# A change to a kernel

A Trainium2 kernel in Tile. Each change is traced through the code before it is run; then its result is given, and at the end why.

## The inputs

From the reference program:

~~~python
D_MODEL = 2048
BATCH = 1
SEQ = 256
DEPTH = 2
D_FF = 4 * D_MODEL
NORM_EPS = 1e-6
MLA_HEADS = 8
MLA_Q_RANK = 512
MLA_KV_RANK = 512
MLA_NOPE_DIM = 128
MLA_ROPE_DIM = 64
MLA_V_DIM = 128
ROPE_THETA = 10000.0
Q_BLOCK = 128
MOBA_HEADS = 8
MOBA_HEAD_DIM = 128
MOBA_BLOCK = 256
MOBA_TOPK = 3
MOBA_Q_CHUNK = 16
DIL_WINDOWS = (128, 512, 2048)
DIL_RATES = (1, 4, 16)
N_DIL = 3
DIL_HEADS_PER_GROUP = 4
DIL_HEAD_DIM = 128
SWA_Q_HEADS = 16
SWA_KV_HEADS = 2
SWA_HEAD_DIM = 64
SWA_WINDOW = 128
BAND = 128
EVEN_IN = MLA_Q_RANK + MLA_KV_RANK + MLA_ROPE_DIM + 3 * MOBA_HEADS * MOBA_HEAD_DIM
EVEN_OUT = MLA_HEADS * MLA_V_DIM + MOBA_HEADS * MOBA_HEAD_DIM
ODD_IN = 3 * N_DIL * DIL_HEADS_PER_GROUP * DIL_HEAD_DIM + (SWA_Q_HEADS + 2 * SWA_KV_HEADS) * SWA_HEAD_DIM
ODD_OUT = DIL_HEADS_PER_GROUP * DIL_HEAD_DIM + SWA_Q_HEADS * SWA_HEAD_DIM
kernel_name = "hybrid_mla_moba_dilated_swa_trunk"
_drawn_inputs = setup_inputs
def setup_inputs(seed: int = 0) -> dict:
    key = jax.random.key(seed)
    ks = jax.random.split(key, 15)
    n_even = (DEPTH + 1) // 2
    n_odd = DEPTH // 2
    f32 = jnp.float32
    def w(k, shape, fan_in):
        return jax.random.normal(k, shape, f32) * fan_in ** -0.5
    def gain(k, shape):
        return 1.0 + 0.05 * jax.random.normal(k, shape, f32)
    return {
        "x": jax.random.normal(ks[0], (BATCH, SEQ, D_MODEL), f32),
        "attn_norm": gain(ks[1], (DEPTH, D_MODEL)),
        "mlp_norm": gain(ks[2], (DEPTH, D_MODEL)),
        "w_up": w(ks[3], (DEPTH, D_MODEL, D_FF), D_MODEL),
        "w_down": w(ks[4], (DEPTH, D_FF, D_MODEL), D_FF),
        "ev_w_in": w(ks[5], (n_even, D_MODEL, EVEN_IN), D_MODEL),
        "ev_q_norm": gain(ks[6], (n_even, MLA_Q_RANK)),
        "ev_w_uq": w(ks[7], (n_even, MLA_Q_RANK, MLA_HEADS * (MLA_NOPE_DIM + MLA_ROPE_DIM)), MLA_Q_RANK),
        "ev_kv_norm": gain(ks[8], (n_even, MLA_KV_RANK)),
        "ev_w_ukv": w(ks[9], (n_even, MLA_KV_RANK, MLA_HEADS * (MLA_NOPE_DIM + MLA_V_DIM)), MLA_KV_RANK),
        "ev_w_out": w(ks[10], (n_even, EVEN_OUT, D_MODEL), EVEN_OUT),
        "od_w_in": w(ks[11], (n_odd, D_MODEL, ODD_IN), D_MODEL),
        "od_sinks": 0.5 * jax.random.normal(ks[12], (n_odd, SWA_Q_HEADS), f32),
        "od_w_out": w(ks[13], (n_odd, ODD_OUT, D_MODEL), ODD_OUT),
        "final_norm": gain(ks[14], (D_MODEL,)),
    }
def setup_inputs(seed=0):
    import zlib
    import numpy as np
    out = dict(_drawn_inputs(seed))
    spreads = {}
    factors = {'ev_q_norm': 8.0, 'ev_kv_norm': 5.621, 'od_sinks': 10.608}
    for name, (base, spread) in spreads.items():
        noise = np.random.default_rng([zlib.crc32(name.encode()), seed]).standard_normal(out[name].shape)
        drawn = base * np.exp(spread * noise) if base else spread * noise
        out[name] = __import__('jax').numpy.asarray(drawn.astype(out[name].dtype))
    for name, factor in factors.items():
        out[name] = (out[name] * factor).astype(out[name].dtype)
    return out
~~~

## The kernel

This version passes the check below. Parts that the changes do not touch are left out, as marked.

~~~python
import math
from contextlib import ExitStack
import numpy as np
import concourse.bass as bass
import concourse.tile as tile
from concourse import mybir
# ... lines 7 to 12 stand in the diff
P = 128
T = 256
D = 2048
KT = D // P
FF = 8192
# ... lines 18 to 26 stand in the diff
    def __init__(self, budget):
# ... lines 28 to 46 stand in the diff
            while job in self.jobs and job[1] <= self.t:
                if job[2] and used and used + job[2] > self.budget:
                    break
                used += job[2]
                self.step(job)
        self.t += 1
# ... lines 53 to 67 stand in the diff
    tmp = ctx.enter_context(tc.tile_pool(name="tmp", bufs=1))
    psum = ctx.enter_context(tc.tile_pool(name="psum", bufs=1, space=bass.MemoryType.PSUM))
# ... lines 70 to 75 stand in the diff
    mm = nc.tensor.matmul
    def f32(ap):
        return ap.bitcast(F32)
    def side():
        return psum.tile([P, 2, 512], F32, name="side", bufs=2)
    def temp():
        return tmp.tile([P, 2, T], F32, name="t", bufs=3)
    def split_into(dst, src, scale=1.0):
# ... lines 84 to 121 stand in the diff
        if b == 0:
            act(acc, xT[b], AF.Square)
        else:
            t = temp()
            act(t, xT[b], AF.Square)
# ... lines 127 to 129 left out
    def sum_squares(acc, ms, size):
        ps = side()
        for tok in range(2):
            mm(ps[:, 0, tok:tok + 1], acc[:, 0, tok * P:(tok + 1) * P], ones[:, 0:1], start=True, stop=True)
        nc.vector.tensor_scalar(ms, ps[:, 0, 0:2], 1.0 / size, EPS, op0=OP.mult, op1=OP.add)
    def broadcast(r, rB):
        ps = side()
        for tok in range(2):
# ... lines 138 to 147 stand in the diff
        else:
            nc.gpsimd.tensor_tensor(r, ms, mhalf, op=OP.pow)
        st["r"] = r
        yield 1, 0.3
        rB = res.tile([P, T], F32, name="rB", bufs=2)
# ... lines 153 to 161 stand in the diff
        if b == 7:
            start_norm(power)
    def x_done(b, g0, power):
        if b == 0:
            new_phase()
        jobs.spawn(x_job(b, g0, power), keys=[("xs", st["n"], b)])
        jobs.step(jobs.owner[("xs", st["n"], b)])
# ... lines 169 to 181 stand in the diff
        return res_
    def evac(ps, dst, scale=None, rB=None):
        t = temp()
        act(t, ps[:, :, T:], AF.Copy, scale=1.0 if scale is None else scale)
        o = dst if rB is None else t
        if scale is None:
            tt(o, ps[:, :, 0:T], t, op=OP.add)
        else:
            stt(o, ps[:, :, 0:T], scale, t, op0=OP.mult, op1=OP.add)
        if rB is not None:
            tt(dst, t, rB[:, None, :].to_broadcast([P, 2, T]), op=OP.mult)
    def scores(pairs, dist, cs, u):
        ps = side()
# ... lines 195 to 209 left out
    def normalise(u, rl):
        for h in range(2):
            nc.vector.tensor_scalar(u[:, h, 0:P], u[:, h, 0:P], rl[:, 0, h:h + 1], None, op0=OP.mult)
            nc.vector.tensor_scalar(u[:, h, P:], u[:, h, P:], rl[:, 1, h:h + 1], None, op0=OP.mult)
    def transpose_p(u, pT):
        ps = side()
        for h in range(2):
            for i in range(3):
# ... lines 218 to 223 stand in the diff
        scores(pairs, dist, cs, u)
        neg_max(u, nm)
        if sink is not None:
            nsk = sink.unsqueeze(1).to_broadcast([P, 2, 2])
            tt(nm, nm, nsk, op=OP.min)
# ... lines 229 to 232 left out
        if sink is not None:
            act(e, e, AF.Exp)
        yield 1, 0
        if sink is not None:
            tt(l, l, e, op=OP.add)
# ... lines 238 to 247 stand in the diff
            o = ps[:, 0, (h % n) * T:(h % n + 1) * T]
            mm(o, v(h, 0), pT[:, h, 0:T], start=(n == 2 or h == 0), stop=False)
            mm(o[:, P:T], v(h, 1), pT[:, h, T:3 * P], start=False, stop=(n == 2 or h == 1))
        split_into(dst, ps[:, 0, 0:n * T].rearrange("p (n t) -> p n t", t=T))
        for k in keys:
            jobs.done.add(k)
    stream = []
# ... lines 255 to 265 stand in the diff
        ps = block.ps
# ... lines 267 to 273 stand in the diff
            m = block.mov(kt)
            if block.kind == "N":
                for tok in range(2):
                    o = ps[:, tok, 0:T]
                    xh, xl = m[:, tok * P:(tok + 1) * P], m[:, T + tok * P:T + (tok + 1) * P]
# ... lines 279 to 289 left out
        if block.count == block.total:
            block.done(ps)
    def even_mixer():
        g_attn, g_mlp = 0, 32
        pool_ctx = ExitStack()
        E = {}
# ... lines 296 to 301 stand in the diff
            nc.gpsimd.dma_start(dist, c_dist[:, 0:2])
            E["kA"] = pool.tile([P, T], F32, name="kA")
# ... lines 304 to 333 stand in the diff
            rB = tmp.tile([P, T], F32, name="lrB", bufs=1)
            broadcast(r, rB)
            for b in range(2):
                lat = E[name, b]
                for j in range(2):
# ... lines 339 to 341 left out
                ls = E[name, "s", b] = pool.tile([P, 2, 2 * T], F32R, name=f"{name}s{b}")
                split_into(ls, lat)
            jobs.done.add(name)
        def lat_mov(name):
            def m(kt):
# ... lines 347 to 372 stand in the diff
                mm(ps[:, 0, j * T:(j + 1) * T], perm, src[:, j], start=True, stop=True)
            b = temp()
            cosB = E["rope"][:, 0:1].to_broadcast([P, n, T])
            sinB = E["rope"][:, 1:2].to_broadcast([P, n, T])
            tt(b[:, 0:n], ps[:, 0, 0:n * T].rearrange("p (n t) -> p n t", t=T), sinB, op=OP.mult)
# ... lines 378 to 380 left out
        def kpe_done(ps):
# ... lines 382 to 387 left out
            def job():
                rotate(kp, 1, [(slice(0, 64), E["kA"][0:64].unsqueeze(1)),
                               (slice(64, 128), E["kB"][64:128].unsqueeze(1))])
                jobs.done.add("kpe")
# ... lines 392 to 398 stand in the diff
        def dst(i):
            if oT[i] is None:
                oT[i] = E["pool"].tile([P, 2, 2 * T], F32R, name=f"oT{i}")
            return oT[i]
        def moba(pr):
# ... lines 404 to 424 stand in the diff
                    Block("N", w_chunks(ev_w_in, c0 + 2048, kk), mov, dv)]
        uq = ev_w_uq.rearrange("(k p) (h c) -> p k h c", p=P, c=192)
        ukv = ev_w_ukv.rearrange("(k p) (h c) -> p k h c", p=P, c=256)
        kl = list(range(4))
        def cut(view, h0, n, a, b):
            def load(raw):
                rv = raw.rearrange("p (k h c) -> p k h c", h=n, c=b - a)
                for h in range(n):
                    nc.sync.dma_start(rv[:, :, h], view[:, :, h0 + h, a:b])
            return [(load, kl)]
        def mla_rope(r):
            def done(ps):
                qp = E["qp", r] = E["pool"].tile([P, 2, T], F32, name="qp", bufs=2)
                evac(ps, qp, scale=sc_a)
                def job():
                    rotate(qp, 2, [(slice(0, 128), qp)])
                    jobs.done.add(("qp", r))
                    yield 1, 0
                jobs.spawn(job(), keys=[("qp", r)], delay=2, pe=0.9)
            return Block("T", cut(uq, 4 * r, 4, 128, 192), lat_mov("latq"), done)
# ... lines 445 to 466 stand in the diff
        B = [b for pr in range(4) for b in moba(pr)]
        A = [mla(pr) for pr in range(4)]
# ... lines 469 to 484 stand in the diff
                tt(xT[b], ps[:, :, 0:T], xT[b], op=OP.add)
                tt(xT[b], ps[:, :, T:], xT[b], op=OP.add)
                x_done(b, g0, 1)
            return f
        blocks = [Block("T", chunks(b * T), mov, done(b)) for b in range(8)]
# ... lines 490 to 496 left out
    def odd_mixer():
        g_mlp = 48
        n0 = 3
        pool_ctx = ExitStack()
        E = {}
        mov = xs_of(n0)
        kk = list(range(KT))
        def open_pool():
            pool = E["pool"] = pool_ctx.enter_context(tc.tile_pool(name="odd", bufs=1, reuse_waits="tile"))
            dist = E["dist"] = pool.tile([P, 4, 3 * P], F32, name="odist")
# ... lines 507 to 518 left out
        oD = [None] * 8
# ... lines 520 to 537 left out
        def swa(i):
            view = od_w_in.rearrange("(k p) c -> p k c", p=P)
            chunks = []
            for a in range(0, KT, 4):
                def load(raw, a=a):
                    rv = raw.rearrange("p (k v c) -> p k v c", v=2, c=P)
                    for v in range(2):
# ... lines 545 to 562 stand in the diff
                evac(ps, q, scale=0.125, rB=st["rB"])
                need("skv")
                for h in range(2):
                    j = 2 * i + h
                    oD[j] = E["pool"].tile([P, 1, 2 * T], F32R, name=f"oD{j}")
# ... lines 568 to 577 stand in the diff
        sc = 128.0 ** -0.5
        def dil(sp):
            S = {"n": 0}
            blocks = []
            def tile_(name, shape, bufs):
                return E["pool"].tile(shape, F32, name=name, bufs=bufs)
            def dq(g):
                def done(ps):
                    if g == 0:
                        S["mg"] = tile_("mg", [P, 2, 2, 3], 2)
                    S["q", g] = tile_("dqk", [P, 2, T], 4)
                    evac(ps, S["q", g], scale=sc, rB=st["rB"])
                return done
            def dk(g):
                def done(ps):
                    k = S["k", g] = tile_("dqk", [P, 2, T], 4)
                    evac(ps, k, rB=st["rB"])
                    jobs.spawn(score_job(g), keys=[("ds", sp, g)], delay=2, pe=1.3)
                    if g == 2:
                        jobs.spawn(soft_job(), keys=[("dp", sp)], delay=3)
# ... lines 598 to 627 left out
            def dv(g):
                def done(ps):
                    v = S["v", g] = tile_("qd", [P, 2, T], 4)
                    for tok in range(2):
                        act(v[:, tok], ps[:, tok, 0:T], AF.Copy, scale=st["r"][:, tok:tok + 1])
                    if g == 2:
                        jobs.spawn(pv_job(), keys=[("oc", sp)], delay=1, pe=2.6)
                return done
# ... lines 636 to 663 left out
                def load(raw, a=a):
                    rv = raw.rearrange("p (k c) -> p k c", c=T)
                    for v in range(2):
                        r0 = 512 + 512 * v + 64 * a
                        nc.sync.dma_start(rv[64 * v:64 * v + 64],
                                          od_w_out[r0:r0 + 256].rearrange("(k p) c -> p k c", p=64)[:, :, c0:c0 + T])
# ... lines 670 to 679 left out
    def mlp(layer, last):
        n0 = 2 + 2 * layer
        mov = xs_of(n0)
        g_next = 16
        pool_ctx = ExitStack()
        E = {}
        def open_pool():
            E["pool"] = pool_ctx.enter_context(tc.tile_pool(name=f"mlp{layer}", bufs=1, reuse_waits="tile"))
            if last:
                fn = E["fn"] = E["pool"].tile([P, D], F32, name="fn")
                nc.gpsimd.dma_start(fn, final_norm.unsqueeze(0).to_broadcast([P, D]))
        NGRP = 2
        W = FF // NGRP
# ... lines 693 to 696 left out
            def f(ps):
                r = E["pool"].tile([P, 2, T], F32, name="hr", bufs=3)
                t = temp()
                act(t, ps[:, :, T:], AF.Copy)
                tt(t, ps[:, :, 0:T], t, op=OP.add)
                stt(r, t, 0.0, t, op0=OP.max, op1=OP.mult)
                def job():
                    h = hs[grp, b] = E["pool"].tile([P, 2, 2 * T], F32R, name=f"h{b}")
                    split_into(h, r)
                    jobs.done.add(("h", layer, grp, b))
                    yield 1, 0
                jobs.spawn(job(), keys=[("h", layer, grp, b)], delay=1)
            return f
        def down_done(grp, b):
            def f(ps):
# ... lines 712 to 715 left out
                rB = E.setdefault("rB", st["rB"])
# ... lines 717 to 724 left out
        for grp in range(NGRP):
            for b in range(nb):
                add(Block("T", w_chunks(up, grp * W + b * T, list(range(KT))), mov, up_done(grp, b)))
            def h_mov(kt, grp=grp):
                need(("h", layer, grp, kt // 2))
# ... lines 730 to 843 stand in the diff
_INS = ["x", "attn_norm", "mlp_norm", "w_up", "w_down", "ev_w_in", "ev_q_norm", "ev_w_uq", "ev_kv_norm",
# ... lines 845 to 854 stand in the diff
    cos, sin = np.cos(ang), np.sin(ang)
    rope = np.stack([np.concatenate([cos] * 4), np.concatenate([-sin, sin] * 2)], 1).astype(np.float32)
    q, k = np.arange(P)[:, None], np.arange(P)[None, :]
    d = np.concatenate([q - k, P + q - k, q - k], 1)
    ok = [d >= 0, d >= 0, (d >= 0) & (d < 128), (d >= 0) & (d <= 128),
# ... lines 860 to 866 stand in the diff
    nc = bacc.Bacc("TRN2", target_bir_lowering=False, num_devices=1)
    arrays, args = {}, []
    consts = _constants()
    for name in _INS + list(consts):
# ... lines 871 to 874 left out
        args.append(nc.dram_tensor(name, a.shape, mybir.dt.from_np(a.dtype), kind="ExternalInput").ap())
# ... lines 876 to 880 left out
~~~

## The check

Each version is built for the chip and then run in the instruction-level simulator with its race detector on. The run must end, and the outputs must be finite and agree with the reference within bounds. A version can fail by a data race, a semaphore race, a deadlock, NaN or inf, wrong values, a read of memory that it has not written, or a refusal by the build. The simulator fills memory that was never written with NaN and refuses most reads of bytes that still belong to an earlier tile. Tile gives a tile its slot at its first write; tiles of one tag take their slots in the order in which the code first writes them, while other ready work may be reordered; a deadlock over slots is found when the kernel is built. The race detector takes semaphore waits and drains, with what follows from them, as order. Queue order serves between TensorE's matmuls and transposes, except in the row-tile case below; on another engine it does not order a compute instruction's write after an earlier compute instruction's read, whatever the distance. It also counts as data races, when nothing orders them, two engines on one PSUM bank and 32-partition quadrant, reads included; two matmuls from different row tiles of one tiling mode into one bank and quadrant; and two Pool instructions in which different Q7 cores both read or both write the same 16 partitions, the cores being counted from each operand's start partition. A wait on an engine's compute instruction covers its earlier compute instructions. Most reads of SBUF or PSUM bytes last written under another tensor's name are refused, padding included.

## Change 1, to the kernel above

~~~diff
--- before.py
+++ after.py
@@ -7,6 +7,7 @@
 from concourse._compat import with_exitstack
 F32 = mybir.dt.float32
 F32R = mybir.dt.float32r
+BF16 = mybir.dt.bfloat16
 AF = mybir.ActivationFunctionType
 OP = mybir.AluOpType
 X = mybir.AxisListType.X
@@ -18,9 +19,6 @@
 EPS = 1e-6
 BIG = 1e37
 RAW_BUFS, HI_BUFS, LO_BUFS = 5, 5, 4
-LO_AHEAD = LO_BUFS - 1
-HI_AHEAD = HI_BUFS - 1
-LOAD_AHEAD = RAW_BUFS + LO_AHEAD - 1
 def slopes(n):
     return [float(2.0 ** (-8.0 * (i + 1) / n)) for i in range(n)]
 class Jobs:
@@ -28,19 +26,26 @@
         self.t, self.budget = 0, budget
         self.jobs, self.done, self.owner = [], set(), {}
     def spawn(self, gen, keys=(), delay=0, pe=0.0):
-        job = [gen, self.t + delay, pe]
+        job = [gen, self.t + delay, pe, False]
         self.jobs.append(job)
         for k in keys:
             self.owner[k] = job
     def step(self, job):
+        job[3] = True
         try:
             delay, pe = next(job[0])
             job[1], job[2] = self.t + delay, pe
         except StopIteration:
             self.jobs.remove(job)
+        job[3] = False
     def need(self, key):
         while key not in self.done:
-            self.step(self.owner[key])
+            last = self.owner[key]
+            for job in list(self.jobs):
+                if job in self.jobs and not job[3]:
+                    self.step(job)
+                if job is last or key in self.done:
+                    break
     def tick(self):
         used = 0.0
         for job in list(self.jobs):
@@ -53,15 +58,24 @@
     def drain(self):
         while self.jobs:
             self.step(self.jobs[0])
+class Ring:
+    def __init__(self, jobs, bufs):
+        self.jobs, self.bufs, self.keys = jobs, bufs, []
+    def full(self):
+        return len(self.keys) >= self.bufs and self.keys[-self.bufs] not in self.jobs.done
+    def take(self, key):
+        if self.full():
+            self.jobs.need(self.keys[-self.bufs])
+        self.keys.append(key)
 class Block:
-    def __init__(self, kind, chunks, mov, done, split=None, pre=None):
+    def __init__(self, kind, chunks, mov, done, views=None):
         self.kind, self.chunks, self.mov, self.done = kind, chunks, mov, done
-        self.split, self.pre = split, pre
+        self.views = views
         self.total = sum(len(c[1]) for c in chunks)
         self.count, self.ps = 0, None
 @with_exitstack
 def trunk(ctx, tc, x, attn_norm, mlp_norm, w_up, w_down, ev_w_in, ev_q_norm, ev_w_uq, ev_kv_norm,
-          ev_w_ukv, ev_w_out, od_w_in, od_sinks, od_w_out, final_norm, c_misc, c_rope, c_dist, out):
+          ev_w_ukv, ev_w_out, od_w_in, od_sinks, od_w_out, final_norm, c_perm, c_rope, c_dist, out):
     nc = tc.nc
     wts = ctx.enter_context(tc.tile_pool(name="wts", bufs=1))
     res = ctx.enter_context(tc.tile_pool(name="res", bufs=1))
@@ -70,6 +84,7 @@
     ctx.enter_context(tc.manual_schedule())
     jobs = Jobs(1.7)
     need = jobs.need
+    ring_u, ring_p, ring_qkv = Ring(jobs, 2), Ring(jobs, 2), Ring(jobs, 8)
     act = nc.scalar.activation
     tt = nc.vector.tensor_tensor
     stt = nc.vector.scalar_tensor_tensor
@@ -84,38 +99,53 @@
         act(dst[:, :, 0:T], src, AF.Copy, scale=scale)
         tt(dst[:, :, T:], src, f32(dst[:, :, 0:T]), op=OP.subtract)
     xr = x.rearrange("b (t p) d -> p (b t) d", p=P)
-    x_stack = ExitStack()
-    xin_pool = x_stack.enter_context(tc.tile_pool(name="xin", bufs=1, reuse_waits="tile"))
+    xr = x.rearrange("b (t p) d -> p (b t) d", p=P)
     xin = []
-    for b in range(8):
-        xin.append(xin_pool.tile([P, 2, T], F32, name=f"xin{b}"))
-    misc = res.tile([P, 3, P], F32, name="misc")
-    nc.scalar.dma_start(misc, c_misc)
-    ident, perm, ones = misc[:, 0], misc[:, 1], misc[:, 2]
     NG = 72
-    grow = xin_pool.tile([NG, P], F32, name="grow")
-    nc.scalar.dma_start(grow[0:32], attn_norm.rearrange("l (k p) -> (l k) p", p=P))
-    nc.gpsimd.dma_start(grow[32:64], mlp_norm.rearrange("l (k p) -> (l k) p", p=P))
-    nc.gpsimd.dma_start(grow[64:68], ev_q_norm.rearrange("l (k p) -> (l k) p", p=P))
-    nc.gpsimd.dma_start(grow[68:72], ev_kv_norm.rearrange("l (k p) -> (l k) p", p=P))
-    for b in range(8):
+    gT = res.tile([P, NG], F32, name="gT")
+    g_both = tmp.tile([P, 2, P], F32, name="t", bufs=3)
+    g_first, g_rest = g_both[0:16, 0], g_both[0:56, 1]
+    rows = "l (k p) -> (l k) p"
+    nc.scalar.dma_start(g_first, attn_norm[0:1].rearrange(rows, p=P))
+    jp = tmp.tile([P, P], mybir.dt.int32, name="t", bufs=3)
+    nc.gpsimd.iota(jp, pattern=[[1, P]], base=0, channel_multiplier=-1)
+    misc = res.tile([P, 2, P], F32, name="misc")
+    ident, perm = misc[:, 0], misc[:, 1]
+    warm = tmp.tile([P, 512], BF16, name="t", bufs=3)
+    nc.vector.memset(warm, 0.0)
+    ones = res.tile([P, 2], F32, name="ones")
+    nc.vector.memset(ones, 1.0)
+    nc.vector.tensor_scalar(ident, jp, 0.0, None, op0=OP.is_equal)
+    nc.gpsimd.dma_start(g_rest[0:16], attn_norm[1:2].rearrange(rows, p=P))
+    nc.gpsimd.dma_start(g_rest[16:48], mlp_norm.rearrange(rows, p=P))
+    nc.gpsimd.dma_start(g_rest[48:52], ev_q_norm.rearrange(rows, p=P))
+    nc.gpsimd.dma_start(g_rest[52:56], ev_kv_norm.rearrange(rows, p=P))
+    nc.gpsimd.dma_start(perm, c_perm)
+    def keep_warm(n):
+        ps = side()
+        for _ in range(n):
+            mm(ps[:, 0], warm[:, 0:P], warm, start=True, stop=True)
+    def load_x(b):
         nc.sync.dma_start(xin[b], xr[:, :, b * T:(b + 1) * T])
+    def gains(src, n, c):
+        ps = side()
+        nc.tensor.transpose(ps[:, 0, 0:n], src, ident[0:n, 0:n])
+        nc.vector.tensor_copy(gT[:, c:c + n], ps[:, 0, 0:n])
     mhalf = res.tile([P, 2], F32, name="mhalf")
     nc.vector.memset(mhalf, -0.5)
     xT = [res.tile([P, 2, T], F32, name=f"xT{b}") for b in range(8)]
+    xs_all = res.tile([P, KT, 2 * T], F32R, name="xs")
     st = {}
     def new_phase():
-        st["xs"] = [None] * 8
         st["acc"] = res.tile([P, 2, T], F32, name="acc", bufs=1)
         st["n"] = st.get("n", 0) + 1
     def make_xs(b, g0):
-        n, acc, xs_list = st["n"], st["acc"], st["xs"]
-        xs = xs_list[b] = res.tile([P, 2, 2 * T], F32R, name=f"xs{b}")
+        xs = xs_all[:, 2 * b:2 * b + 2]
         for j in range(2):
             g = gT[:, g0 + 2 * b + j:g0 + 2 * b + j + 1]
             act(xs[:, j, 0:T], xT[b][:, j], AF.Copy, scale=g)
             stt(xs[:, j, T:], xT[b][:, j], g, f32(xs[:, j, 0:T]), op0=OP.mult, op1=OP.subtract)
-        jobs.done.add(("xs", n, b))
+        jobs.done.add(("xs", st["n"], b))
         squares(b)
     def squares(b):
         acc = st["acc"]
@@ -138,10 +168,13 @@
             nc.tensor.transpose(ps[:, 0, tok * P:(tok + 1) * P],
                                 r[:, tok:tok + 1].to_broadcast([P, P]), ident)
         act(rB, ps[:, 0, 0:T], AF.Copy)
-    def norm_job(n, power):
+    def norm_job(n, power, fill_ms=None):
         acc = st["acc"]
         ms = tmp.tile([P, 2], F32, name="ms", bufs=2)
-        sum_squares(acc, ms, D)
+        if fill_ms is None:
+            sum_squares(acc, ms, D)
+        else:
+            fill_ms(ms)
         r = res.tile([P, 2], F32, name="r", bufs=2)
         if power == 1:
             nc.vector.reciprocal(r, ms)
@@ -153,9 +186,9 @@
         broadcast(r, rB)
         st["rB"] = rB
         jobs.done.add(("rB", n))
-    def start_norm(power):
+    def start_norm(power, fill_ms=None):
         n = st["n"]
-        jobs.spawn(norm_job(n, power), keys=[("rB", n)], delay=2, pe=0.6)
+        jobs.spawn(norm_job(n, power, fill_ms), keys=[("rB", n)], delay=2, pe=0.6)
     def x_job(b, g0, power):
         yield 1, 0
         make_xs(b, g0)
@@ -169,13 +202,15 @@
     def xs_of(n):
         def mov(kt):
             need(("xs", n, kt // 2))
-            return st["xs"][kt // 2][:, kt % 2]
+            return xs_all[:, kt]
         return mov
-    def w_chunks(w, c0, kts, per=4):
+    def w_chunks(w, c0, kts, sizes=None):
         view = w.rearrange("(k p) c -> p k c", p=P)
         res_ = []
-        for i in range(0, len(kts), per):
-            ks = kts[i:i + per]
+        i = 0
+        for size in sizes or [4] * (len(kts) // 4):
+            ks = kts[i:i + size]
+            i += size
             def load(raw, a=ks[0], n=len(ks)):
                 nc.sync.dma_start(raw.rearrange("p (k c) -> p k c", c=T)[:, 0:n], view[:, a:a + n, c0:c0 + T])
             res_.append((load, ks))
@@ -218,6 +253,10 @@
                 nc.tensor.transpose(ps[:, h, i * P:(i + 1) * P], u[:, h, i * P:(i + 1) * P], ident)
         act(pT, ps[:, :, 0:3 * P], AF.Copy)
     def att_job(pool, pairs, dist, cs, v, dst, keys, cost, sink=None):
+        me = keys[0]
+        while ring_u.full():
+            yield 1, cost
+        ring_u.take(("u", me))
         u = pool.tile([P, 2, 3 * P], F32, name="u", bufs=2)
         nm = pool.tile([P, 2, 2], F32, name="nm", bufs=3)
         l = pool.tile([P, 2, 2], F32, name="l", bufs=3)
@@ -238,10 +277,17 @@
         rl = pool.tile([P, 2, 2], F32, name="rl", bufs=3)
         nc.vector.reciprocal(rl, l)
         normalise(u, rl)
-        yield 1, 0.7
+        yield 2, 0.7
+        while ring_p.full():
+            yield 1, 0.7
+        ring_p.take(me)
         pT = pool.tile([P, 2, 3 * P], F32, name="pT", bufs=2)
         transpose_p(u, pT)
-        yield 1, 1.3
+        jobs.done.add(("u", me))
+        yield 2, 1.3
+        while not v:
+            yield 1, 1.3
+        v = v[0]
         ps = side()
         n = dst.shape[1]
         for h in range(2):
@@ -255,11 +301,6 @@
     def add(block):
         for i in range(len(block.chunks)):
             stream.append((block, i))
-    def hook(f):
-        stream.append((None, f))
-    def default_split(raw, hi, lo):
-        yield lambda: act(hi, raw, AF.Copy)
-        yield lambda: tt(lo, raw, f32(hi), op=OP.subtract)
     def consume(block, i, hi, lo):
         if block.ps is None:
             block.ps = psum.tile([P, 2, 512], F32, name="mm", bufs=2)
@@ -267,7 +308,17 @@
         w = P if block.kind == "K" else T
         hi = hi.rearrange("p (k c) -> p k c", c=w)
         lo = lo.rearrange("p (k c) -> p k c", c=w)
-        for n, kt in enumerate(block.chunks[i][1]):
+        kts = block.chunks[i][1]
+        if block.kind == "last" and block.count + len(kts) == block.total:
+            for j in range(2):
+                c = slice(j * P, (j + 1) * P)
+                for n, kt in enumerate(kts):
+                    m = block.mov(kt)
+                    mm(ps[:, j, 0:T], lo[:, n, c], m[:, 0:T], start=False, stop=False)
+                    mm(ps[:, j], hi[:, n, c], m, start=False, stop=(n == len(kts) - 1))
+            block.done(ps)
+            return
+        for n, kt in enumerate(kts):
             first = block.count == 0
             block.count += 1
             last = block.count == block.total
@@ -296,6 +347,9 @@
         phase = {}
         def open_pool():
             pool = E["pool"] = pool_ctx.enter_context(tc.tile_pool(name="even", bufs=1, reuse_waits="tile"))
+            xin.extend(pool.tile([P, 2, T], F32, name=f"oT{b}") for b in range(8))
+        def load_consts():
+            pool = E["pool"]
             rope = E["rope"] = pool.tile([P, 2, T], F32, name="rope")
             nc.gpsimd.dma_start(rope, c_rope)
             dist = E["dist"] = pool.tile([P, 2, 3 * P], F32, name="dist")
@@ -304,30 +358,38 @@
             E["kB"] = pool.tile([P, T], F32, name="kB")
             nc.gpsimd.memset(E["kA"][64:128], 0.0)
             nc.gpsimd.memset(E["kB"][0:64], 0.0)
-        def qkv():
+        def qkv(key):
+            ring_qkv.take(key)
             return E["pool"].tile([P, 2, T], F32, name="qkv", bufs=8)
         n0 = 1
         mov = xs_of(n0)
         def lat_done(name, b, g0):
             def done(ps):
-                need(("rB", n0))
-                lat = E[name, b] = qkv()
-                evac(ps, lat, rB=st["rB"])
+                lat = E[name, b] = qkv(name)
+                evac(ps, lat)
+                if b == 1:
+                    jobs.spawn(lat_job(name, g0), keys=[name], delay=2)
+            return done
+        def lat_job(name, g0):
+            pool = E["pool"]
+            while not jobs.done >= ({("rB", n0)} if name == "latq" else {("rB", n0), "latq sums"}):
+                yield 1, 0
+            acc = E["pool"].tile([P, 2, T], F32, name="lacc", bufs=1)
+            for b in range(2):
+                lat = E[name, b]
+                tt(lat, lat, st["rB"][:, None, :].to_broadcast([P, 2, T]), op=OP.mult)
                 if b == 0:
-                    acc = E[name, "acc"] = E["pool"].tile([P, 2, T], F32, name="lacc", bufs=1)
                     act(acc, lat, AF.Square)
                 else:
                     t = temp()
                     act(t, lat, AF.Square)
-                    acc = E[name, "acc"]
                     tt(acc, acc, t, op=OP.add)
                     tt(acc[:, 0], acc[:, 0], acc[:, 1], op=OP.add)
-                    jobs.spawn(lat_job(name, g0), keys=[name], delay=2, pe=0.6)
-            return done
-        def lat_job(name, g0):
-            pool = E["pool"]
+                yield 1, 0
+            yield 1, 0.6
             ms = tmp.tile([P, 2], F32, name="ms", bufs=2)
-            sum_squares(E[name, "acc"], ms, 512)
+            sum_squares(acc, ms, 512)
+            jobs.done.add(name + " sums")
             r = tmp.tile([P, 2], F32, name="lr", bufs=2)
             nc.gpsimd.tensor_tensor(r, ms, mhalf, op=OP.pow)
             yield 1, 0.3
@@ -347,26 +409,21 @@
                 need(name)
                 return E[name, "s", kt // 2][:, kt % 2]
             return m
-        for name, c0, g0 in (("latq", 0, 64), ("latkv", 512, 68)):
-            for b in range(2):
-                add(Block("T", w_chunks(ev_w_in, c0 + b * T, list(range(KT))), mov,
-                          lat_done(name, b, g0), pre=None))
+        lat_blocks = [Block("T", w_chunks(ev_w_in, c0 + b * T, list(range(KT)), sizes), mov, lat_done(name, b, g0))
+                      for name, c0, g0, sizes in (("latq", 0, 64, [2, 2, 4, 4, 4]), ("latkv", 512, 68, None))
+                      for b in range(2)]
+        for i in range(5):
+            stream.extend((b, i) for b in lat_blocks[0:2])
+        add(lat_blocks[2])
+        add(lat_blocks[3])
         def kpe_load(a):
             view = ev_w_in.rearrange("(k p) c -> p k c", p=P)
             return lambda raw: nc.sync.dma_start(
                 raw.rearrange("p (k c) -> p k c", c=64)[:, 0:8], view[:, a:a + 8, 1024:1088])
-        def kpe_split(raw, hi, lo):
+        def kpe_views(dst, raw):
             rv = raw[:, 0:512].rearrange("p (k c) -> p k c", c=64)
-            hv = hi.rearrange("p (k d c) -> p k d c", d=2, c=64)
-            lv = lo.rearrange("p (k d c) -> p k d c", d=2, c=64)
-            def f():
-                for d in range(2):
-                    act(hv[:, :, d], rv, AF.Copy)
-            def g():
-                for d in range(2):
-                    tt(lv[:, :, d], rv, f32(hv[:, :, d]), op=OP.subtract)
-            yield f
-            yield g
+            dv = dst.rearrange("p (k d c) -> p k d c", d=2, c=64)
+            return [(dv[:, :, d], rv) for d in range(2)]
         def rotate(src, n, outs):
             ps = side()
             for j in range(n):
@@ -392,7 +449,7 @@
                 yield 1, 0
             jobs.spawn(job(), keys=["kpe"], delay=2, pe=0.5)
         add(Block("K", [(kpe_load(0), list(range(8))), (kpe_load(8), list(range(8, 16)))], mov, kpe_done,
-                  split=kpe_split))
+                  views=kpe_views))
         sc_b, sc_a = 128.0 ** -0.5, 192.0 ** -0.5
         sl8 = slopes(8)
         oT = [None] * 8
@@ -404,21 +461,20 @@
             c0 = 1088 + pr * T
             S = {}
             def dq(ps):
-                S["q"] = qkv()
+                S["q"] = qkv(("eo", 4 + pr))
                 evac(ps, S["q"], scale=sc_b, rB=st["rB"])
             def dk(ps):
-                S["k"] = qkv()
-                evac(ps, S["k"], rB=st["rB"])
+                k = qkv(("eo", 4 + pr))
+                evac(ps, k, rB=st["rB"])
+                q, S["v"], i = S["q"], [], 4 + pr
+                jobs.spawn(att_job(E["pool"], [[(q[:, h], k[:, h])] for h in range(2)], E["dist"][:, 0],
+                                   [-sl8[2 * pr + h] for h in range(2)], S["v"], dst(i), [("eo", i)], 1.3),
+                           keys=[("eo", i)], delay=2, pe=1.3)
             def dv(ps):
-                v = S["v"] = qkv()
+                v = qkv(("eo", 4 + pr))
                 for tok in range(2):
                     act(v[:, tok], ps[:, tok, 0:T], AF.Copy, scale=st["r"][:, tok:tok + 1])
-                q, k = S["q"], S["k"]
-                i = 4 + pr
-                jobs.spawn(att_job(E["pool"], [[(q[:, h], k[:, h])] for h in range(2)], E["dist"][:, 0],
-                                   [-sl8[2 * pr + h] for h in range(2)],
-                                   lambda h, kb: v[:, kb, h * P:(h + 1) * P], dst(i), [("eo", i)], 1.3),
-                           keys=[("eo", i)], delay=1, pe=1.3)
+                S["v"].append(lambda h, kb: v[:, kb, h * P:(h + 1) * P])
             kk = list(range(KT))
             return [Block("T", w_chunks(ev_w_in, c0, kk), mov, dq),
                     Block("T", w_chunks(ev_w_in, c0 + 1024, kk), mov, dk),
@@ -445,22 +501,22 @@
         def mla(pr):
             S = {}
             def dq(ps):
-                S["q"] = qkv()
+                S["q"] = qkv(("eo", pr))
                 evac(ps, S["q"], scale=sc_a)
             def dk(ps):
-                S["k"] = qkv()
-                evac(ps, S["k"])
-            def dv(ps):
-                v = S["v"] = qkv()
-                act(v, ps[:, :, 0:T], AF.Copy)
+                k = qkv(("eo", pr))
+                evac(ps, k)
                 need("kpe")
                 need(("qp", pr // 2))
-                q, k, qp = S["q"], S["k"], E["qp", pr // 2][:, pr % 2]
+                q, qp, S["v"] = S["q"], E["qp", pr // 2][:, pr % 2], []
                 jobs.spawn(att_job(E["pool"], [[(q[:, 0], k[:, 0]), (qp, E["kA"])],
                                                [(q[:, 1], k[:, 1]), (qp, E["kB"])]], E["dist"][:, 1],
-                                   [-1.0, -1.0], lambda h, kb: v[:, kb, h * P:(h + 1) * P],
-                                   dst(pr), [("eo", pr)], 2.6),
-                           keys=[("eo", pr)], delay=1, pe=2.6)
+                                   [-1.0, -1.0], S["v"], dst(pr), [("eo", pr)], 2.6),
+                           keys=[("eo", pr)], delay=2, pe=2.6)
+            def dv(ps):
+                v = qkv(("eo", pr))
+                act(v, ps[:, :, 0:T], AF.Copy)
+                S["v"].append(lambda h, kb: v[:, kb, h * P:(h + 1) * P])
             return [Block("T", cut(uq, 2 * pr, 2, 0, 128), lat_mov("latq"), dq),
                     Block("T", cut(ukv, 2 * pr, 2, 0, 128), lat_mov("latkv"), dk),
                     Block("N", cut(ukv, 2 * pr, 2, 128, 256), lat_mov("latkv"), dv)]
@@ -469,16 +525,14 @@
         A = [mla_rope(0)] + A[0] + A[1] + [mla_rope(1)] + A[2] + A[3]
         for i, b in enumerate(B):
             add(b)
-            if 1 <= i < 11 and A:
+            for _ in range((i < 11) + (i in (3, 5, 7))):
                 add(A.pop(0))
-                if i >= 7 and A:
-                    add(A.pop(0))
         assert not A
         def o_mov(kt):
             need(("eo", kt // 2))
             return oT[kt // 2][:, kt % 2]
         out_proj(ev_w_out, lambda c0: w_chunks(ev_w_out, c0, list(range(KT))), o_mov, g_mlp)
-        return open_pool, pool_ctx.close
+        return open_pool, pool_ctx.close, load_consts
     def out_proj(w, chunks, mov, g0):
         def done(b):
             def f(ps):
@@ -545,18 +599,10 @@
                         c0 = 4608 + 512 * v + P * i
                         nc.sync.dma_start(rv[:, :, v], view[:, a:a + 4, c0:c0 + P])
                 chunks.append((load, kk[a:a + 4]))
-            def split(raw, hi, lo):
+            def views(dst, raw):
                 rv = raw.rearrange("p (k v h c) -> p k v h c", k=4, v=2, h=2)
-                hv = hi.rearrange("p (k h v c) -> p k h v c", k=4, v=2, h=2)
-                lv = lo.rearrange("p (k h v c) -> p k h v c", k=4, v=2, h=2)
-                def f():
-                    for h in range(2):
-                        act(hv[:, :, h], rv[:, :, :, h], AF.Copy)
-                def g():
-                    for h in range(2):
-                        tt(lv[:, :, h], rv[:, :, :, h], f32(hv[:, :, h]), op=OP.subtract)
-                yield f
-                yield g
+                dv = dst.rearrange("p (k h v c) -> p k h v c", k=4, v=2, h=2)
+                return [(dv[:, :, h], rv[:, :, :, h]) for h in range(2)]
             def done(ps):
                 need(("rB", n0))
                 q = E["pool"].tile([P, 2, T], F32, name="qd", bufs=4)
@@ -568,10 +614,10 @@
                     vs = (E["vA"], E["vB"])
                     jobs.spawn(att_job(E["pool"], [[(q[:, h], E["kA"])], [(q[:, h], E["kB"])]],
                                        E["dist"][:, 0], [-sl16[j], -sl16[j + 8]],
-                                       lambda hh, kb: vs[hh][:, kb], oD[j], [("od", j)], 1.3,
+                                       [lambda hh, kb: vs[hh][:, kb]], oD[j], [("od", j)], 1.3,
                                        sink=E["nsk"][:, j::8]),
                                keys=[("od", j)], delay=2, pe=1.3)
-            return Block("T", chunks, mov, done, split=split)
+            return Block("T", chunks, mov, done, views=views)
         for i in range(4):
             add(swa(i))
         sl12 = slopes(12)
@@ -730,114 +776,179 @@
                 return hs[grp, kt // 2][:, kt % 2]
             wd = down[grp * W:(grp + 1) * W]
             for b in range(8):
-                add(Block("T", w_chunks(wd, b * T, list(range(W // P))), h_mov, down_done(grp, b)))
+                final = last and grp == NGRP - 1 and b == 7
+                add(Block("last" if final else "T", w_chunks(wd, b * T, list(range(W // P))), h_mov,
+                          (lambda ps: last_block(E, ps)) if final else down_done(grp, b)))
         return open_pool, pool_ctx.close
     def final_block(E, b):
         if b == 0:
             new_phase()
-            st["o"] = []
+            st["o"] = res.tile([P, 2, D], F32, name="xs")
         def job():
             yield 2, 0.5
             squares(b)
+            if b == 6:
+                acc = st["acc"]
+                tt(acc[:, 0], acc[:, 0], acc[:, 1], op=OP.add)
             ps = side()
-            o = res.tile([P, 2, T], F32, name=f"xs{b}")
-            st["o"].append(o)
             pv = ps[:, 0].rearrange("p (t c) -> p t c", c=T)
             for tok in range(2):
                 for j in range(2):
                     nc.tensor.transpose(pv[:, tok, j * P:(j + 1) * P], xT[b][:, j, tok * P:(tok + 1) * P], ident)
             fn = E["fn"][:, b * T:(b + 1) * T]
-            tt(o, pv, fn[:, None, :].to_broadcast([P, 2, T]), op=OP.mult)
-            if b == 7:
-                finish()
+            tt(st["o"][:, :, b * T:(b + 1) * T], pv, fn[:, None, :].to_broadcast([P, 2, T]), op=OP.mult)
         jobs.spawn(job())
         jobs.step(jobs.jobs[-1])
-    def finish():
+    def last_block(E, ps):
+        jobs.drain()
+        o, acc, xl = st["o"], st["acc"], xT[7]
+        t, sq = temp(), temp()
+        for j in range(2):
+            act(t[:, j], ps[:, j, T:], AF.Copy)
+        for j in range(2):
+            tt(t[:, j], ps[:, j, 0:T], t[:, j], op=OP.add)
+            tt(t[:, j], t[:, j], E["rB"], op=OP.mult)
+            tt(xl[:, j], xl[:, j], t[:, j], op=OP.add)
+            act(sq[:, j], xl[:, j], AF.Square)
+        sums, turn = side(), side()
+        def add_up(a, first, last):
+            for tok in range(2):
+                mm(sums[:, tok, 0:1], a[:, tok * P:(tok + 1) * P], ones[:, 0:1], start=first, stop=last)
+        def turn_out(j):
+            for tok in range(2):
+                nc.tensor.transpose(turn[:, j, tok * P:(tok + 1) * P], xl[:, j, tok * P:(tok + 1) * P], ident)
+            c0 = 7 * T + j * P
+            tt(o[:, :, c0:c0 + P], turn[:, j, 0:T].rearrange("p (t c) -> p t c", c=P),
+               E["fn"][:, None, c0:c0 + P].to_broadcast([P, 2, P]), op=OP.mult)
+        add_up(acc[:, 0], True, False)
+        turn_out(0)
+        add_up(sq[:, 0], False, False)
+        add_up(sq[:, 1], False, True)
         ms = tmp.tile([P, 2], F32, name="ms", bufs=2)
-        sum_squares(st["acc"], ms, D)
+        nc.vector.tensor_scalar(ms, sums[:, :, 0], 1.0 / D, EPS, op0=OP.mult, op1=OP.add)
         r = res.tile([P, 2], F32, name="r", bufs=2)
         nc.gpsimd.tensor_tensor(r, ms, mhalf, op=OP.pow)
-        o = st["o"]
+        turn_out(1)
         ov = out.rearrange("b (t p) d -> p (b t) d", p=P)
-        for b in range(8):
+        W = D // 4
+        for q in range(4):
+            c = slice(q * W, (q + 1) * W)
+            nc.vector.tensor_scalar(o[:, 0, c], o[:, 0, c], r[:, 0:1], None, op0=OP.mult)
+            act(o[:, 1, c], o[:, 1, c], AF.Copy, scale=r[:, 1:2])
             for tok in range(2):
-                s = o[b][:, tok]
-                if b % 3 == 2:
-                    act(s, s, AF.Copy, scale=r[:, tok:tok + 1])
-                else:
-                    nc.vector.tensor_scalar(s, s, r[:, tok:tok + 1], None, op0=OP.mult)
-            (nc.sync if b % 2 == 0 else nc.scalar).dma_start(ov[:, :, b * T:(b + 1) * T], o[b])
+                nc.sync.dma_start(ov[:, tok, c], o[:, tok, c])
     phases = []
     for f in (even_mixer, lambda: mlp(0, False), odd_mixer, lambda: mlp(1, True)):
         a = len(stream)
-        opened, closed = f()
-        phases.append((a, opened, closed))
-    starts = {a: i for i, (a, _, _) in enumerate(phases)}
+        phases.append((a,) + tuple(f()))
+    starts = {p[0]: i for i, p in enumerate(phases)}
     total = len(stream)
-    raws, his, los, splits = {}, {}, {}, {}
-    def load(i):
-        if i < total:
+    raws, his, los = {}, {}, {}
+    at = {"load": 0, "hi": 0, "lo": 0}
+    def load_to(n):
+        while at["load"] < min(n, total):
+            i = at["load"]
             block, c = stream[i]
             raws[i] = wts.tile([P, 1024], F32, name="raw", bufs=RAW_BUFS)
             block.chunks[c][0](raws[i])
-    def split_hi(i):
-        if i < total:
+            at["load"] += 1
+    def views(i, dst, raw):
+        block, c = stream[i]
+        if block.views is not None:
+            return block.views(dst, raw)
+        n = T * len(block.chunks[c][1])
+        return [(dst[:, 0:n], raw[:, 0:n])]
+    def hi_to(n):
+        while at["hi"] < min(n, total):
+            i = at["hi"]
             his[i] = wts.tile([P, 1024], F32R, name="hi", bufs=HI_BUFS)
-            los[i] = wts.tile([P, 1024], F32R, name="lo", bufs=LO_BUFS) if False else None
-            splits[i] = None
-            block, _ = stream[i]
-            raw, hi = raws[i], his[i]
-            if block.split is None:
-                act(hi, raw, AF.Copy)
-            else:
-                los[i] = None
-                it = block.split(raw, hi, hi)
-                next(it)()
-    def split_lo(i):
-        if i < total:
-            lo = los[i] = wts.tile([P, 1024], F32R, name="lo", bufs=LO_BUFS)
-            block, _ = stream[i]
-            raw, hi = raws.pop(i), his[i]
-            if block.split is None:
-                tt(lo, raw, f32(hi), op=OP.subtract)
-            else:
-                it = block.split(raw, hi, lo)
-                next(it)
-                next(it)()
-    ps = side()
-    nc.tensor.transpose(ps[:, 0, 0:NG], grow, ident[0:NG, 0:NG])
-    gT = res.tile([P, NG], F32, name="gT")
-    nc.vector.tensor_copy(gT, ps[:, 0, 0:NG])
-    new_phase()
-    for i in range(RAW_BUFS):
-        load(i)
-    for b in range(8):
-        ps = side()
-        pv = ps[:, 0].rearrange("p (j t) -> p j t", t=T)
+            for d, r in views(i, his[i], raws[i]):
+                act(d, r, AF.Copy)
+            at["hi"] += 1
+    def lo_to(n):
+        while at["lo"] < min(n, total):
+            i = at["lo"]
+            los[i] = wts.tile([P, 1024], F32R, name="lo", bufs=LO_BUFS)
+            raw = raws.pop(i)
+            for (d, r), (h, _) in zip(views(i, los[i], raw), views(i, his[i], raw)):
+                tt(d, r, f32(h), op=OP.subtract)
+            at["lo"] += 1
+            load_to(i + 1 + RAW_BUFS)
+    def split_to(n):
+        hi_to(n)
+        lo_to(n)
+    def chunk(i):
+        block, c = stream[i]
+        consume(block, c, his.pop(i), los.pop(i))
+    ss = res.tile([P, 2, 8], F32, name="ss")
+    xp = {}
+    def x_turn(b):
+        xp[b] = side()[:, 0].rearrange("p (j t) -> p j t", t=T)
         for j in range(2):
             for tok in range(2):
-                nc.tensor.transpose(pv[:, j, tok * P:(tok + 1) * P], xin[b][:, tok, j * P:(j + 1) * P], ident)
-        nc.vector.tensor_copy(xT[b], pv)
-        make_xs(b, 0)
-        if b < HI_AHEAD:
-            split_hi(b)
-        if b < LO_AHEAD:
-            split_lo(b)
-    start_norm(2)
-    x_stack.close()
-    for i in range(RAW_BUFS, LOAD_AHEAD):
-        load(i)
-    for i in range(total):
+                nc.tensor.transpose(xp[b][:, j, tok * P:(tok + 1) * P], xin[b][:, tok, j * P:(j + 1) * P], ident)
+    def x_split(b):
+        if b % 2:
+            nc.vector.tensor_copy(xT[b], xp[b])
+        else:
+            act(xT[b], xp[b], AF.Copy)
+        for k in (2 * b, 2 * b + 1):
+            x_k, g, h = xT[b][:, k % 2], gT[:, k:k + 1], xs_all[:, k, 0:T]
+            act(h, x_k, AF.Copy, scale=g)
+            stt(xs_all[:, k, T:], x_k, g, f32(h), op0=OP.mult, op1=OP.subtract)
+        jobs.done.add(("xs", 1, b))
+    def x_squares(b):
+        t = temp()
+        act(t[:, 0], xin[b][:, 0], AF.Square, accum_out=ss[:, 0, b:b + 1])
+        stt(t[:, 1], xin[b][:, 1], 1.0, xin[b][:, 1], op0=OP.mult, op1=OP.mult, accum_out=ss[:, 1, b:b + 1])
+    def first_ms(ms):
+        nc.vector.tensor_reduce(ms, ss, axis=X, op=OP.add)
+        nc.vector.tensor_scalar(ms, ms, 1.0 / D, EPS, op0=OP.mult, op1=OP.add)
+    def x_sums():
+        for b in range(0, 8, 2):
+            x_squares(b)
+            x_squares(b + 1)
+            yield 1, 0
+        start_norm(2, first_ms)
+        jobs.done.add("sums")
+    phases[0][1]()
+    new_phase()
+    keep_warm(6)
+    for b, n in enumerate((1, 2, 3, 5, 5, 5, 5, 5)):
+        load_x(b)
+        load_to(n)
+    x_turn(0)
+    gains(g_first, 16, 0)
+    x_split(0)
+    split_to(1)
+    keep_warm(1)
+    x_turn(1)
+    keep_warm(2)
+    split_to(2)
+    x_split(1)
+    split_to(3)
+    beside = {0: [2, 3], 2: [4, 5], 4: [6, 7]}
+    START = 6
+    for i in range(START):
+        chunk(i)
+        blocks = beside.get(i, [])
+        for b in blocks:
+            x_turn(b)
+        if i == 5:
+            gains(g_rest, 56, 16)
+        split_to(i + 4)
+        for b in blocks:
+            x_split(b)
+        jobs.tick()
+    phases[0][3]()
+    jobs.spawn(x_sums(), keys=["sums"])
+    for i in range(START, total):
         if i in starts:
-            p = starts[i]
-            if p:
-                phases[p - 1][2]()
-            phases[p][1]()
-        load(i + LOAD_AHEAD)
-        split_hi(i + HI_AHEAD)
-        split_lo(i + LO_AHEAD)
-        block, c = stream[i]
-        consume(block, c, his.pop(i), los.pop(i))
+            phases[starts[i] - 1][2]()
+            phases[starts[i]][1]()
+        hi_to(i + HI_BUFS)
+        lo_to(i + LO_BUFS)
+        chunk(i)
         jobs.tick()
     jobs.drain()
     phases[-1][2]()
@@ -845,10 +956,7 @@
         "ev_w_ukv", "ev_w_out", "od_w_in", "od_sinks", "od_w_out", "final_norm"]
 _LAYERED = {"ev_w_in", "ev_w_uq", "ev_w_ukv", "ev_w_out", "od_w_in", "od_w_out"}
 def _constants():
-    misc = np.zeros((P, 3, P), np.float32)
-    misc[:, 0] = np.eye(P)
-    misc[:, 1] = np.eye(P)[np.arange(P) ^ 32]
-    misc[:, 2] = 1.0
+    perm = np.eye(P, dtype=np.float32)[np.arange(P) ^ 32]
     half = 32
     inv = np.float32(10000.0) ** (-np.arange(half, dtype=np.float32) / np.float32(half))
     ang = np.arange(T, dtype=np.float32)[None, :] * inv.astype(np.float32)[:, None]
@@ -860,7 +968,7 @@
           (d >= 0) & (d % 4 == 0), (d >= 0) & (d % 16 == 0)]
     val = [d, 0 * d, d, d, d, d]
     dist = np.stack([np.where(o, v, BIG) for o, v in zip(ok, val)], 1).astype(np.float32)
-    return {"c_misc": misc, "c_rope": np.ascontiguousarray(rope), "c_dist": np.ascontiguousarray(dist)}
+    return {"c_perm": perm, "c_rope": np.ascontiguousarray(rope), "c_dist": np.ascontiguousarray(dist)}
 def kernel(**inputs):
     import concourse.bacc as bacc
     from concourse.bass_utils import run_bass_kernel_spmd
~~~

### Trace

1. The diff, in order.
   - BF16 is added and the AHEAD constants go.
   - `Jobs` entries gain a running flag; `need` steps every job up to the owner.
   - `Ring` is new (u 2, pT 2, qkv 8); `Block` takes `views`.
   - Setup: `g_both`, `jp` and `warm` under tag "t"; `ident` built by iota and compare; `ones` is a tile; `gT` is filled in two parts.
   - `xs_all` replaces eight xs tiles.
   - `norm_job` takes `fill_ms`; `w_chunks` takes `sizes`; `att_job` takes rings and a list `v`.
   - `consume` gains kind "last".
   - Even mixer: `xin` under tags oT{b}, `load_consts`, a longer `lat_job`, interleaved latq blocks, attention spawned at `dk`.
   - swa and kpe use `views`. The tail becomes `last_block`. The driver is rewritten.

2. Tag "t", bufs=3: does a `temp()` starve while `g_both` is held until `gains(g_rest, 56, 16)` at i == 5? The first three writes are the DMA to `g_first`, the iota and the memset of `warm`; they fill three slots. `x_split` uses no temp. The first `evac` comes when a latq block ends. That block has chunks at stream entries 0, 2, 4, 6 and 8, so it ends at i=8. By then `g_both` has had its last read, `jp` was last read by `is_equal`, and `warm` by `keep_warm(2)`. No temp is written earlier, so no wait cycle arises.

3. Gains. `g_first` holds 16 rows that become columns 0..15. `g_rest` holds 16+32+4+4 = 56 rows for columns 16..71: attn layer 1 at 16, mlp at 32, q at 64, kv at 68, matching g0 values 32, 64 and 68. All 56 rows are DMA-written before the transpose. `x_split` uses k up to 15 only. `jp` holds j-p, so the compare gives the identity; `perm` still comes from a DMA.

4. PSUM. "side" takes 2×2 banks and "mm" 2×2, which is all 8. At start the side order is warm, x_turn(0), gains, warm, x_turn(1), warm; each third user waits on a copy issued before it. At i=0, `x_turn(2)` and `x_turn(3)` take both slots and are read by `x_split` in the same trip. The two interleaved latq blocks hold the two mm tiles; block 2 at entry 10 follows the evacuation at i=8. Each accumulation has its own banks, and the Trainium skill's PSUM page limits a `first_mm` clear to the bank it writes, so neither group disturbs the other.

5. Does `mov` find its xs? Entries 0,1 use kt 0-1 (xs 0); 2,3 use kt 2-3 (xs 1); 4,5 use kt 4-7 (xs 2,3, split after chunk 0); 6,7 use xs 4,5 (after chunk 2); 8,9 use xs 6,7 (after chunk 4). Every key is in `done` first.

6. Weight slots. After chunk 0, `split_to(4)` writes lo 3, the fourth slot. After chunk 5, `split_to(9)` writes lo 8 over lo 4, already consumed. At i=6, `hi_to(11)` writes hi 10 over hi 5, and `lo_to(10)` writes lo 9 over lo 5. Both were consumed at chunk 5. `load_to(i + 1 + RAW_BUFS)` reloads a raw only after its lo read. Two-kt chunks load, split and read 512 columns. At the end `min(n, total)` stops each.

7. First norm. `xin[b]` is [P, tok, col], and each accumulator column holds a token's sum over 256 columns; `tensor_reduce` over eight gives [P,2]. `x_sums` is spawned at t=6 and yields four times; `start_norm` runs at i=10, and rB is ready about i=13. Could `need("latq")` spin, as norm_job stands after latq in the list? Its first call is in `mla_rope(0)`, entry 24 (20 entries, then B0's four), well after 13. `accum_out` on `stt` must sum rather than apply op1; the printed lines do not show its reduction.

8. lacc, bufs=1: latkv loops until "latq sums", added after `sum_squares` has read acc. The second first-write follows all reads.

9. `xin` and `oT` share tags. `xin` is last read in `x_sums`, about ticks 6-9; `oT` is first written at the end of an attention job, after entry 28. `open_pool` for phase 0 runs before the loads, and `i in starts` with i≥6 skips phase 0.

10. `ring_qkv`. The takes run latq×2, latkv×2, eo4 q, eo4 k, eo0 q, eo4 v, eo0 k (needs latq), eo5 q, eo0 v, eo1 q (need latkv), eo5 k (needs eo4, its v taken eighth), eo1 k, eo5 v (needs eo0, v taken eleventh). Later: take 18 needs eo5 (v at 15), 20 needs eo1 (v at 16), 25 needs eo6 (v at 22), 26 needs eo2 (v at 21), 28 needs eo2. Each owner has its v before it is awaited. The pops number 11+3 = 14, the length of A.

11. Can two `ring_p` holders wait for v while the needed job is shut out? At take 15 only eo5 and eo1 lack v; eo1 was spawned one take before and eo0 stands ahead in the list. The cycle would require eo0 to be overtaken twice, which the list order makes remote. `u` frees at `transpose_p`, before the v wait.

12. Odd phase: "qd" bufs=4 holds the four swa q tiles. Could ring stalls leave their score reads after a fifth write? With two u slots and roughly eight ticks per pair, the last scores come near tick 34 of the phase, while the first dil v cannot end before entry 47, and the fourth slot is wanted later still. The ordering holds.

13. `xs_all` is overwritten in place. Out-projection and the second down group come after every reader in the stream, so no old reader follows a new value. `o` reuses tag "xs" (16 KiB in 32 KiB) after the last up group.

14. Tail. The acc fold happens at b == 6, before `last_block`, since `jobs.drain()` runs first. `sums` accumulates acc, sq0 and sq1 per token half in separate banks, with `start` only on the first. `turn` is another tile. `o` columns 1792..2047 are written before quarter q=3 is scaled. Kind "last" for its first seven chunks falls to lines left out of `consume`; they are not judged.

15. `jp`, the iota's output, is read by VectorE, which Tile orders by semaphore. SBUF shrinks because the xin pool is gone.

16. No certain fault appears. The riskiest access is the qkv slot reuse, closed by `self.jobs.need(self.keys[-self.bufs])`. Remaining doubt lies in the `stt` accumulator and in left-out lines. The forecast is a pass.

Verdict before the run: it passes the check (chance of passing: 76 in 100).

### Result

The version passed the check.

## Why change 1 passed

A near version deadlocked:

~~~text
DeadlockException: Deadlock detected!
Tile lacc_728 (needed by I-730, InstActivation from kernel.py::372) is waiting for a slot of tag 'lacc' (without tag= or offset=, a tile's tag is its name) of pool 'even' (bufs=1); all of that tag's slots are held by lacc_725.
Tile raw_771 (needed by I-772, InstDMACopy from kernel.py::215) is waiting for a slot of tag 'raw' (without tag= or offset=, a tile's tag is its name) of pool 'wts' (bufs=5); all of that tag's slots are held by raw_621, raw_643, raw_674, raw_702, raw_735.
If the tiles on a line above must be live at the same time, raise bufs= for their tag or give some of them another tag.
  line 949, in kernel: with tile.TileContext(nc) as tc:
~~~

From that version to this one (the hunks that bear on the fault; 6 others are left out):

~~~diff
--- before.py
+++ after.py
@@ -363,5 +373,5 @@
         def lat_job(name, g0):
             pool = E["pool"]
-            while ("rB", n0) not in jobs.done:
+            while not jobs.done >= ({("rB", n0)} if name == "latq" else {("rB", n0), "latq sums"}):
                 yield 1, 0
             acc = E["pool"].tile([P, 2, T], F32, name="lacc", bufs=1)
@@ -377,7 +387,8 @@
                     tt(acc[:, 0], acc[:, 0], acc[:, 1], op=OP.add)
                 yield 1, 0
-            yield 0, 0.6
+            yield 1, 0.6
             ms = tmp.tile([P, 2], F32, name="ms", bufs=2)
             sum_squares(acc, ms, 512)
+            jobs.done.add(name + " sums")
             r = tmp.tile([P, 2], F32, name="lr", bufs=2)
             nc.gpsimd.tensor_tensor(r, ms, mhalf, op=OP.pow)
@@ -870,8 +906,8 @@
         nc.vector.tensor_scalar(ms, ms, 1.0 / D, EPS, op0=OP.mult, op1=OP.add)
     def x_sums():
-        for b in range(8):
+        for b in range(0, 8, 2):
+            x_squares(b)
+            x_squares(b + 1)
             yield 1, 0
-            x_squares(b)
-        yield 1, 0
         start_norm(2, first_ms)
         jobs.done.add("sums")
~~~

The weak place is tag "lacc", `bufs=1`, shared by the latq and latkv jobs. Each writes it with `act(acc, lat, AF.Square)` and last reads it in `sum_squares(acc, ms, 512)`, with yields between. The rule, from the code and the message: in this kernel, where `tc.manual_schedule()` fixes each engine's order, latkv's first write should come after latq's last read in the code, since the one slot is freed only after that read and a write that waits for it holds up what is written after it on its engine.

The passing version enforces this. latkv loops until "latq sums" is in `jobs.done`, and that key is added only after `sum_squares`.

The near version waited on `("rB", n0)` alone. By the printed schedule its nine yields in `x_sums` put `start_norm` at i=15 and rB at i=18. The latq job, already waiting, starts at i=19. The latkv job, spawned at i=17 with delay 2, is due at i=19 too. So latkv writes lacc while latq has yet to read it. The message fits: lacc_728, needed by an InstActivation, waits for lacc_725. The pair is likely latkv behind latq, as names are not printed; the raw tiles probably queue behind it.

Here four yields put rB at i=13, so latq reads at i=17 and latkv starts at i=19. The guard holds whatever the timing.

On a chip. No chip run of this version is shown, and a pass in the simulator leaves that open.

The trace in hindsight. Step 8 decided it, naming the key and the read before it. Three steps contain false words.

Step 2: "No temp is written earlier". `x_squares` calls `temp()` from the tick at i=6, before the evacuation at i=8. That is still after the `g_rest` read at i=5.

Step 4: "each third user waits on a copy issued before it". `gains` follows `keep_warm(6)`, and `keep_warm(2)` follows `keep_warm(1)`; those tiles are only written by matmuls, never copied.

Step 15: "SBUF shrinks because the xin pool is gone". `x_stack.close()` already came before any phase pool opened.

Step 11 ("remote") was a guess, and step 12's entry 47 rested on left-out lines. The pass settles both orders for this build, and the `stt` accumulator in the simulator.

To carry over. When generator jobs that yield share a one-slot tag, check that the second job's first write comes in the code after the first job's last read, for instance by a gate on a key set after that read; a common input both wait for does not secure this.
